# A change to a kernel

A Trainium2 kernel in Tile. Each change is traced through the code before it is run; then its result is given, and at the end why.

## The inputs

From the reference program:

~~~python
D_MODEL = 1024
BATCH = 1
SEQ = 512
DEPTH = 2
CHUNK = 64
N_EVEN = (DEPTH + 1) // 2
N_ODD = DEPTH // 2
EPS = 1e-6
POOL_WIDTH = D_MODEL // 2
POOL_WINDOWS = (2, 4, 8, 16)
POOL_N_GROUPS = len(POOL_WINDOWS)
POOL_GROUP = POOL_WIDTH // POOL_N_GROUPS
ATT_HEAD_DIM = 64
ATT_HEADS = (D_MODEL // 2) // ATT_HEAD_DIM
ATT_WIDTH = ATT_HEADS * ATT_HEAD_DIM
ATT_PREV_CHUNKS = 8
REL_CLIP = 256
MIX_IN = POOL_WIDTH + 3 * ATT_WIDTH
MIX_OUT = POOL_WIDTH + ATT_WIDTH
SSM_EXPAND = 2
SSM_D_INNER = SSM_EXPAND * D_MODEL
SSM_HEAD_DIM = 64
SSM_HEADS = SSM_D_INNER // SSM_HEAD_DIM
SSM_GROUPS = 8
SSM_HEADS_PER_GROUP = SSM_HEADS // SSM_GROUPS
SSM_D_STATE = 128
SSM_D_CONV = 4
SSM_CONV_DIM = SSM_D_INNER + 2 * SSM_GROUPS * SSM_D_STATE
SSM_IN = SSM_D_INNER + SSM_CONV_DIM + SSM_HEADS
DT_MIN = 0.001
DT_MAX = 0.1
MOE_GROUPS = 4
MOE_EXPERTS_PER_GROUP = 8
MOE_EXPERTS = MOE_GROUPS * MOE_EXPERTS_PER_GROUP
MOE_TOP_K = 2
MOE_D_FF = D_MODEL // 8
N_EVEN_2 = (DEPTH + 1) // 2
def setup_inputs(seed=0):
    out = dict(first_inputs(seed))
    for name, value in second_inputs(seed + 1).items():
        if name != "x":
            out[name + "_2"] = value
    return out
def setup_inputs(seed=0):
    import zlib
    import numpy as np
    out = dict(_drawn_inputs(seed))
    spreads = {}
    factors = {'pool_scale': 3.438,
     'rel_bias': 4.537,
     'ssm_conv_b': 5.634,
     'ssm_norm_w': 2.728,
     'moe_b_group': 6.864,
     'moe_b_expert': 6.677,
     'ev_q_norm_2': 8.0,
     'ev_k_norm_2': 8.0,
     'ev_v_norm_2': 3.865,
     'od_a_re_2': 64.0,
     'od_log_dt_2': 18.171,
     'od_b_re_2': 29.136,
     'od_b_im_2': 28.168,
     'od_c_re_2': 29.672,
     'od_c_im_2': 29.168,
     'ffn_conv_b_2': 3.437,
     'od_a_im_2': 6.325}
    for name, (base, spread) in spreads.items():
        noise = np.random.default_rng([zlib.crc32(name.encode()), seed]).standard_normal(out[name].shape)
        drawn = base * np.exp(spread * noise) if base else spread * noise
        out[name] = __import__('jax').numpy.asarray(drawn.astype(out[name].dtype))
    for name, factor in factors.items():
        out[name] = (out[name] * factor).astype(out[name].dtype)
    return out
~~~

## The kernel

This version passes the check below. Parts that the changes do not touch are left out, as marked.

~~~python
import math
from contextlib import ExitStack
import numpy as np
import concourse.bass as bass
import concourse.tile as tile
from concourse import mybir
F32 = mybir.dt.float32
F32R = mybir.dt.float32r
I32 = mybir.dt.int32
AF = mybir.ActivationFunctionType
ALU = mybir.AluOpType
PSUM = bass.MemoryType.PSUM
DRAM = bass.MemoryType.DRAM
ADD, MUL, SUB, MAX, MIN = ALU.add, ALU.mult, ALU.subtract, ALU.max, ALU.min
T = 512
EPS = 1e-6
CAP = 128
MOE_W = 4
ENG = [mybir.EngineType.PE, mybir.EngineType.DVE, mybir.EngineType.Activation, mybir.EngineType.Pool]
def _pack(w):
    k, n = w.shape
    return np.ascontiguousarray(
        w.reshape(k // 128, 128, n // 128, 128).transpose(2, 1, 0, 3)).reshape(n // 128, 128, k)
def _pack_tail(w):
    k, n = w.shape
    return np.ascontiguousarray(w.reshape(k // 128, 128, n).transpose(1, 0, 2)).reshape(128, k // 128 * n)
def _col(v):
    return v.reshape(-1, 128).T
def _padcol(v):
    return np.concatenate([v.reshape(-1, 1), np.zeros((128 - v.size, 1), np.float32)])
_COLS = {}
def layout(i):
# ... lines 33 to 35 left out
    at = 0
    def col(name, m):
        nonlocal at
        _COLS[name] = (at, m.shape[1])
        at += m.shape[1]
        cols.append(m)
# ... lines 42 to 61 left out
    col("qg", np.tile(f["ev_q_norm_2"][0], 2).reshape(128, 1))
    col("kg", np.tile(f["ev_k_norm_2"][0], 2).reshape(128, 1))
# ... lines 64 to 95 left out
    def pair(v):
        return v.reshape((32, 2, 64) + v.shape[2:]).transpose((1, 2, 0) + tuple(range(3, v.ndim + 1)))
# ... lines 98 to 106 left out
def build(tc, A, out, dbg=None, upto=None, cap=CAP):
    with ExitStack() as ctx:
        _build(ctx, tc, A, out, dbg or {}, upto, cap)
def _build(ctx, tc, A, out, dbg, upto, cap):
    nc = tc.nc
    V, S, G, PE = nc.vector, nc.scalar, nc.gpsimd, nc.tensor
    def pool(stack, name, **kw):
        return stack.enter_context(tc.tile_pool(name=name, bufs=1, reuse_waits="tile", **kw))
# ... lines 115 to 119 left out
    def tl(p, shape, tag, bufs=1, dt=F32):
        return p.tile(list(shape), dt, name=tag, tag=tag, bufs=bufs)
    def f_(tag="f", bufs=8, n=T):
        return tl(fp, [128, n], tag, bufs)
    phase = {}
    def ps_(tag="ps", bufs=3):
        return tl(pp if tag in ("ps", "pm") else phase["px"], [128, T], tag, bufs)
    def dump(name, aps):
        if name in dbg:
            for c, ap in enumerate(aps):
                nc.sync.dma_start(dbg[name][c], ap)
    cols = tl(cp, A["cols"].shape, "cols")
    nc.scalar.dma_start(cols, A["cols"])
    def C(name, j=0, n=1):
        o = _COLS[name][0]
        return cols[:, o + j:o + j + n]
# ... lines 136 to 141 left out
    G.iota(jp, pattern=[[1, 128]], base=0, channel_multiplier=-1)
    ident = tl(cp, [128, 128], "ident")
    V.tensor_scalar(ident, jp, 0.0, None, op0=ALU.is_equal)
    before = tl(cp, [128, 128], "before")
    V.tensor_scalar(before, jp, 0.0, None, op0=ALU.is_gt)
# ... lines 147 to 163 left out
    def split(src, hi, lo, scale=None):
        if scale is None:
            S.activation(hi, src, AF.Copy)
            V.tensor_tensor(lo, src, hi.bitcast(F32), op=SUB)
        else:
            S.activation(hi, src, AF.Copy, scale=scale)
            V.scalar_tensor_tensor(lo, src, scale, hi.bitcast(F32), op0=MUL, op1=SUB)
    def hl(p, bufs, src=None, scale=None):
        hi = tl(p, [128, T], "hi", bufs, F32R)
        lo = tl(p, [128, T], "lo", bufs, F32R)
        if src is not None:
            split(src, hi, lo, scale)
        return hi, lo
    def wload(src, n, parts=1):
        w = tl(wp, [128, 1024], "w", 3)
        nc.sync.dma_start(w[:, :n] if parts == 1 else w[:, :n].rearrange("p (a k) -> p a k", a=parts), src)
        wh = tl(wp, [128, 1024], "wh", 2, F32R)
        wl = tl(wp, [128, 1024], "wl", 2, F32R)
        split(w[:, :n], wh[:, :n], wl[:, :n])
        return wh, wl
    first = []
    def ahead(*srcs):
        first.extend(wload(*s) for s in srcs)
    def lin(src, acts, m=128, ps=None):
# ... lines 188 to 191 left out
        while k < nk:
            n = min(8, nk - k)
            wh, wl = first.pop(0) if first else wload(src[:, k * m:(k + n) * m], n * m)
            for j in range(n):
                h, l = acts[k + j]
                a, b = wh[:, j * m:(j + 1) * m], wl[:, j * m:(j + 1) * m]
                last = k + j == nk - 1
                PE.matmul(ps[:m], a, h, start=(k + j == 0), stop=False)
                PE.matmul(ps[:m], a, l, start=False, stop=False)
                PE.matmul(ps[:m], b, h, start=False, stop=last)
            k += n
        return ps
    def newton(v, n, tag):
        i = tl(fp, [128, n], tag + "i", 2, I32)
        V.tensor_scalar(i, v.bitcast(I32), 1, None, op0=ALU.logical_shift_right)
        y = tl(fp, [128, n], tag + "y", 2)
        V.tensor_scalar(y.bitcast(I32), i, -1.0, float(0x5f3759df), op0=MUL, op1=ADD)
        t = tl(fp, [128, n], tag + "t", 2)
        for _ in range(3):
            V.tensor_tensor(t, y, y, op=MUL)
            V.scalar_tensor_tensor(t, t, -0.5, v, op0=MUL, op1=MUL)
            V.scalar_tensor_tensor(y, t, 1.5, y, op0=ADD, op1=MUL)
        return y
    def sumsq(srcs, scale=None):
        acc = f_("acc", 1)
        for c, x in enumerate(srcs):
# ... lines 218 to 222 left out
            if c:
                V.tensor_tensor(acc, acc, q, op=ADD)
        st = ps_("pm", 2)
        for i in range(4):
            PE.matmul(st[:, i:i + 1], acc[:, i * 128:(i + 1) * 128], ones[:, 0:1], start=True, stop=True)
        return st
    def rstd_of(st, n=1024.0, eps=EPS, w=4, tag="rs"):
        v = tl(fp, [128, w], tag + "v", 2)
        V.tensor_scalar(v, st[:, :w], 1.0 / n, eps, op0=MUL, op1=ADD)
        return newton(v, w, tag)
    def bcast(y, tag="rb", bufs=1, p_=None):
        p = ps_("pm", 2)
        for i in range(4):
            PE.transpose(p[:, i * 128:(i + 1) * 128], y[:, i:i + 1].to_broadcast([128, 128]), ident)
        if tag is None:
            return p
        r = tl(p_ or fp, [128, T], tag, bufs)
        S.activation(r, p, AF.Copy)
        return r
    cact = tl(cp, [128, 8], "cact")
    S.activation(cact, C("c", 0, 8), AF.Silu)
    mods = [tl(cp, [128, 48], f"mod{l}") for l in range(2)]
    def modulate(l, seg, st):
        o = slice(seg * 8, seg * 8 + 8)
        V.tensor_tensor(mods[l][:, o], st[:, :8], C(f"ada_b{l}", seg * 8, 8), op=ADD)
        if seg in (1, 4):
            n = C(f"n1_{l}", 0, 8) if seg == 1 else C(f"n2_{l}", 0, 8)
            V.scalar_tensor_tensor(mods[l][:, o], mods[l][:, o], 1.0, n, op0=ADD, op1=MUL)
    def ada(l, seg, eng, p, bufs=2, lag=0):
# ... lines 252 to 263 left out
        for _ in range(lag):
            yield
        st = ps_("pm", 2)
        for j in range(8):
            PE.matmul(st[:, j:j + 1], acc[:, j * 128:(j + 1) * 128], ones[:, 0:1], start=True, stop=True)
        modulate(l, seg, st)
        yield
    def ada_now(l, seg, p):
# ... lines 272 to 279 left out
        rs = f_()
        S.activation(rs, r, AF.Copy)
        st = ps_("pm", 2)
        for j in range(4):
            PE.matmul(st[:, j:j + 5:4], rs[:, j * 128:(j + 1) * 128], sel, start=True, stop=True)
        modulate(l, seg, st)
    def chain(*gens):
        for g in gens:
            yield from g
    def step(g, n=1):
        for _ in range(n):
            next(g, None)
    def drain(g):
        for _ in g:
            pass
    def mod(l, seg, c):
        return mods[l][:, seg * 8 + c:seg * 8 + c + 1]
    def norm_mod(l, p, bufs, rb=None):
        if rb is None:
            rb = bcast(rstd_of(sumsq(xs)))
        acts = []
        for c in range(8):
            t = f_()
            V.scalar_tensor_tensor(t, xs[c], mod(l, 1, c), rb, op0=MUL, op1=MUL)
            h, lo = hl(p, bufs)
            S.activation(h, t, AF.Identity, bias=mod(l, 0, c))
            V.scalar_tensor_tensor(lo, t, mod(l, 0, c), h.bitcast(F32), op0=ADD, op1=SUB)
            acts.append((h, lo))
        return acts
    def residual(l, seg, c, ps):
        V.scalar_tensor_tensor(xs[c], ps, mod(l, seg, c), xs[c], op0=MUL, op1=ADD)
    def v_rows(vT, vt, c):
        p = ps_("pm", 2)
        for j in range(4):
            PE.transpose(p[:, j * 128:(j + 1) * 128], vT[:, j * 128:(j + 1) * 128], ident)
        V.tensor_copy(vt[:, :, c * 128:(c + 1) * 128], p.rearrange("p (j f) -> p j f", j=4))
    def attend(ap, c, qT, kT, vt, biases, o):
        def values(i, pts):
            for j in range(i + 1):
                for h in range(2):
                    f = (2 * c + h) * 64
                    PE.matmul(o[64 * h:64 * h + 64, i * 128:(i + 1) * 128], vt[:, j, f:f + 64],
                              pts[h][:, j * 128:(j + 1) * 128], start=(j == 0), stop=(j == i))
        late = None
        for i in range(4):
            w = 128 * (i + 1)
            pts = []
            for h in range(2):
                pb = 64 * h
                sp = ps_("pa", 2)
                PE.matmul(sp[:, :w], qT[pb:pb + 64, i * 128:w], kT[pb:pb + 64, :w], start=True, stop=True)
                s = tl(ap, [128, T], "S", 2)
                m = tl(ap, [128, 4], "m", 6)
# ... lines 333 to 340 left out
                V.tensor_scalar(s[:, :w], s[:, :w], m[:, 3:4], None, op0=MUL)
                tp = ps_("pm", 2)
                for j in range(i + 1):
                    PE.transpose(tp[:, j * 128:(j + 1) * 128], s[:, j * 128:(j + 1) * 128], ident)
                pt = tl(ap, [128, T], "PT", 4)
                S.activation(pt[:, :w], tp[:, :w], AF.Copy)
                pts.append(pt)
            if late:
# ... lines 349 to 351 left out
    def mixer0(rb):
        with ExitStack() as st:
# ... lines 354 to 366 left out
            def pooled(g):
                ps = ps_()
                PE.matmul(ps, pw[:, g], ys[g], start=True, stop=True)
                mixed[g] = hl(op, 12, ps, C("psc", g))
            for g in range(4):
                w = 2 << g
                u = f_()
                S.activation(u, lin(A["w_mi"][g], acts), AF.Copy)
                cur = u
                for e in range(g + 1):
# ... lines 377 to 391 left out
            for c in range(4):
# ... lines 393 to 396 left out
                q = tl(ap, [128, T], "q", 2)
                S.activation(q, lq, AF.Copy, scale=0.125)
                k = tl(ap, [128, T], "k", 2)
                S.activation(k, lin(A["w_mi"][8 + c], acts), AF.Copy)
                v = f_()
                S.activation(v, lin(A["w_mi"][12 + c], acts), AF.Copy)
                v_rows(v, vt, c)
                o = ps_("po", 1)
# ... lines 405 to 423 left out
    desc = tl(cp, [128, 8], "desc")
    G.iota(desc, pattern=[[-1, 8]], base=8, channel_multiplier=0, allow_small_or_imprecise_dtypes=True)
    io = tl(cp, [128, 128], "io")
    G.iota(io, pattern=[[1, 128]], base=0, channel_multiplier=0, allow_small_or_imprecise_dtypes=True)
    tok = tl(cp, [128, 4], "tok")
    G.iota(tok, pattern=[[128, 4]], base=0, channel_multiplier=1, allow_small_or_imprecise_dtypes=True)
    srows = tl(dp, [512, 1024], "srows")
    srows2 = tl(dp, [1024, 1024], "srows2")
    pp_d = tl(dp, [2, 8, 128, T], "pp_d")
    def ple_proj(l, p):
# ... lines 434 to 440 left out
        for n in range(8):
# ... lines 442 to 444 left out
            t = f_()
            S.activation(t, lin(A[f"w_pp{l}"][n], acts), AF.Copy, scale=0.5)
            nc.sync.dma_start(pp_d[l, n], t)
            yield
    def moe(l, mp):
        with ExitStack() as st:
# ... lines 451 to 471 left out
            lT = tl(ep, [128, T], "lT")
            S.activation(lT, lp, AF.Copy)
            lq = ps_("pm", 2)
            for i in range(4):
                PE.matmul(lq[:, i * 36:(i + 1) * 36], lT[:, i * 128:(i + 1) * 128], fold, start=True, stop=True)
            lg = tl(ep, [128, 4, 36], "lg")
            V.tensor_tensor(lg, lq[:, :144].rearrange("p (i e) -> p i e", i=4),
                            br[:, None, :].to_broadcast([128, 4, 36]), op=ADD)
            def b3(a, n):
                return a[:, :, None].to_broadcast([128, 4, n])
            def first_max(v, n, tag):
                m = tl(ep, [128, 4], tag + "m")
                V.tensor_reduce(m, v, axis=mybir.AxisListType.X, op=MAX)
                o = tl(ep, [128, 4, n], tag + "o")
                V.tensor_tensor(o, v, b3(m, n), op=ALU.is_ge)
                d = desc[:, 8 - n:][:, None, :].to_broadcast([128, 4, n])
                V.tensor_tensor(o, o, d, op=MUL)
                k = tl(ep, [128, 4], tag + "k")
                V.tensor_reduce(k, o, axis=mybir.AxisListType.X, op=MAX)
                V.tensor_tensor(o, o, b3(k, n), op=ALU.is_equal)
                return m, o
# ... lines 493 to 519 left out
            rp = ps_("pa", 2)
            PE.matmul(rp[:, 0:128], before, both.rearrange("p i e -> p (i e)"), start=True, stop=False)
            for i in range(3):
                n = 3 - i
                PE.matmul(rp[:, 32 * (i + 1):128].rearrange("p (n e) -> p n e", n=n), ones,
                          both[:, i:i + 1, :].to_broadcast([128, n, 32]), start=False, stop=(i == 2))
            off = tl(ep, [128, 32], "off")
            V.tensor_tensor_scan(off, ones[:, 0:32], cn[:, 0:32], 0.0, op0=MUL, op1=ADD)
# ... lines 528 to 551 left out
            for i in range(4):
                for q in range(2):
                    p = ps_("pm", 2)
                    for c in range(4):
                        PE.transpose(p[:, c * 128:(c + 1) * 128], h2[4 * q + c][:, i * 128:(i + 1) * 128], ident)
                    S.activation(hr[i][:, q * 512:(q + 1) * 512], p, AF.Copy)
                nc.sync.dma_start(srows[i * 128:(i + 1) * 128], hr[i])
            ti = tl(ep, [128, 8], "ti", 1, I32)
# ... lines 560 to 563 left out
            P = tl(ep, [128, 8, 128], "hh", 2, F32R).bitcast(F32)
            V.tensor_tensor(P, io[:, None, :].to_broadcast([128, 8, 128]), pf[:, :, None].to_broadcast([128, 8, 128]),
                            op=ALU.is_equal)
            Q = tl(ep, [128, 2, 4, 8], "Q")
# ... lines 568 to 579 left out
            for t in range(8):
                g = yr[t]
                G.indirect_dma_start(out=g, out_offset=None, in_=srows,
                                     in_offset=bass.IndirectOffsetOnAxis(ap=at[:, t:t + 1], axis=0),
                                     bounds_check=511, oob_is_err=False)
                for q in range(2):
                    p = ps_("pm", 2)
                    for c in range(4):
                        PE.transpose(p[:, c * 128:(c + 1) * 128], g[:, (4 * q + c) * 128:(4 * q + c + 1) * 128], ident)
                    o = hT[:, 4 * q:4 * q + 4, t * 128:(t + 1) * 128]
                    pv = p.rearrange("p (c t) -> p c t", c=4)
                    if q:
                        S.activation(o, pv, AF.Copy)
                    else:
                        V.tensor_copy(o, pv)
# ... lines 595 to 598 left out
            def weights(src):
                ws = [tl(mp, [128, 1024], "we", MOE_W) for _ in range(2)] + [tl(wp, [128, 1024], "w", 3)]
                for n in range(3):
                    nc.sync.dma_start(ws[n], src[:, n * 1024:(n + 1) * 1024])
                return ws
            def second(w2, hd, v):
                for q in range(2):
                    p = ps_()
                    for c in range(4):
                        PE.matmul(p[:, c * 128:(c + 1) * 128], w2[:, (4 * q + c) * 128:(4 * q + c + 1) * 128], hd,
                                  start=True, stop=True)
                    o = yT[q][:, :, bass.ds(v, 128)]
                    pv = p.rearrange("p (c t) -> p c t", c=4)
                    if q:
                        S.activation(o, pv, AF.Copy)
                    else:
                        V.tensor_copy(o, pv)
            def place(w, e):
                return nc.values_load(ow[0:1, w, e], engines=ENG, min_val=0, max_val=1024)
            def begin(e):
                v = place(0, slice(e, e + 1))
                ws = weights(A["w_ex"][l, e])
                hh = tl(ep, [128, 8, 128], "hh", 2, F32R)
                hl_ = tl(ep, [128, 8, 128], "hl", 2, F32R)
                win = hT[:, :, bass.ds(v, 128)]
                S.activation(hh, win, AF.Copy)
                G.tensor_tensor(hl_, win, hh.bitcast(F32), op=SUB)
                return ws, v, hh, hl_
            turn = [0]
            def halves(w):
                p, n = (ep, 1) if turn[0] % 3 == 2 else (wp, 2)
                turn[0] += 1
                wh = tl(p, [128, 1024], "wh", n, F32R)
                wl = tl(p, [128, 1024], "wl", n, F32R)
                split(w, wh, wl)
                return wh, wl
            def turned(hd):
                p = ps_("pm", 2)
                PE.transpose(p[:, 0:128], hd, ident)
                ht = tl(ep, [128, 128], "ht", 2)
                S.activation(ht, p[:, 0:128], AF.Copy)
                return ht
            late, now = None, begin(0)
# ... lines 642 to 681 left out
            for t in range(8):
                g = hr[t]
                for q in range(2):
                    p = ps_("pm", 2)
                    for c in range(4):
                        PE.transpose(p[:, c * 128:(c + 1) * 128], yT[q][:, c, t * 128:(t + 1) * 128], ident)
                    if q:
                        S.activation(g[:, 512:], p, AF.Copy)
                    else:
                        V.tensor_copy(g[:, :512], p)
                nc.sync.dma_start(srows2[t * 128:(t + 1) * 128], g)
            for i in range(4):
                for a in range(2):
                    G.indirect_dma_start(out=hr[4 * a + i], out_offset=None, in_=srows2,
                                         in_offset=bass.IndirectOffsetOnAxis(ap=pi_[:, a, i:i + 1], axis=0),
                                         bounds_check=1023, oob_is_err=False)
                S.activation(hr[i], hr[i], AF.Copy, scale=wt[:, 0, i:i + 1])
                V.scalar_tensor_tensor(hr[i], hr[4 + i], wt[:, 1, i:i + 1], hr[i], op0=MUL, op1=ADD)
            for c in range(8):
# ... lines 701 to 722 left out
    def mixer1(upto):
        with ExitStack() as st:
# ... lines 725 to 733 left out
            with ExitStack() as s2:
# ... lines 735 to 746 left out
                nc.scalar.dma_start(acs_d, acs)
                tp = ps_("pm", 2)
                for i in range(4):
                    PE.transpose(tp[:, i * 64:i * 64 + 32], dt[:, i * 128:(i + 1) * 128], ident[:32, :32])
# ... lines 751 to 757 left out
            def conv(ci, bufs):
                ps = lin(A["w_si"][16 + ci], acts)
                c = tl(ap, [128, T], "cv", bufs)
                S.activation(c, ps, AF.Identity, scale=hw[:, 3, ci:ci + 1], bias=hw[:, 4, ci:ci + 1])
                for d in (1, 2, 3):
                    V.scalar_tensor_tensor(c[:, d:], ps[:, :T - d], hw[:, 3 - d, ci:ci + 1], c[:, d:], op0=MUL, op1=ADD)
                t = f_()
                S.activation(t, c, AF.Tanh)
                V.scalar_tensor_tensor(c, t, 1.0, c, op0=ADD, op1=MUL)
                return c
# ... lines 768 to 770 left out
            for g in range(8):
# ... lines 772 to 775 left out
                X = [conv(2 * g + j, 4) for j in range(2)]
                bp = ps_("pm", 2)
                for i in range(4):
                    PE.transpose(bp[:, i * 128:(i + 1) * 128], Bt[:, i * 128:(i + 1) * 128], ident)
# ... lines 780 to 782 left out
                for i in range(4):
                    xp = ps_("pm", 2)
                    for j in range(2):
                        PE.transpose(xp[:, j * 128:(j + 1) * 128], X[j][:, i * 128:(i + 1) * 128], ident)
                    V.tensor_tensor(xd[:, i], xp[:, :256].rearrange("p (r d) -> p r d", r=4),
                                    dr[:, i, 0, 4 * g:4 * g + 4][:, :, None].to_broadcast([128, 4, 64]), op=MUL)
                last = bc.rearrange("p r (i t) -> p i r t", i=4)[:, :, :, 127]
                de = tl(ap, [128, 4, 4], "de", 2)
                V.tensor_tensor(de, last, dr[:, :, 1, 4 * g:4 * g + 4], op=SUB)
                S.activation(de, de, AF.Exp)
                dl = tl(ap, [128, 4, 4], "dl", 2)
                S.activation(dl, last, AF.Exp)
                yp = [ps_("py", 2) for _ in range(2)]
                prev = None
                for i in range(4):
                    tk = slice(i * 128, (i + 1) * 128)
                    cbp = ps_("pa", 1)
                    PE.matmul(cbp[:, :128], Bt[:, tk], Ct[:, tk], start=True, stop=True)
                    cb = tl(ap, [128, 128], "cb", 2)
                    V.tensor_tensor(cb, cbp[:, :128], upto_m, op=MUL)
                    M = tl(ap, [128, 4, 128], "M", 1)
                    for r in range(4):
                        V.tensor_scalar(M[:, r], bc[:, r, tk], dr[:, i, 1, 4 * g + r:4 * g + r + 1], 0.0,
                                        op0=SUB, op1=MIN)
                    S.activation(M, M, AF.Exp)
                    V.tensor_tensor(M, M, cb[:, None, :].to_broadcast([128, 4, 128]), op=MUL)
                    if i:
                        cs = tl(ap, [128, 4, 128], "cs", 1)
                        S.activation(cs, bc[:, :, tk], AF.Exp)
                        V.tensor_tensor(cs, cs, Ct[:, None, tk].to_broadcast([128, 4, 128]), op=MUL)
                    o = [yp[r // 2][64 * (r % 2):64 * (r % 2) + 64, tk] for r in range(4)]
                    for rr in ((0, 1), (2, 3)):
                        for r in rr:
                            PE.matmul(o[r], xd[:, i, r], M[:, r], start=True, stop=(i == 0))
                        if i:
                            for r in rr:
                                PE.matmul(o[r], prev[:, r], cs[:, r], start=False, stop=True)
                    if i < 3:
                        xe = tl(ap, [128, 4, 64], "xe", 1)
                        V.tensor_tensor(xe, xd[:, i], de[:, i][:, :, None].to_broadcast([128, 4, 64]), op=MUL)
                        sp = ps_("pa", 1)
                        PE.matmul(sp[:, :256], Br[:, i], xe.rearrange("p r d -> p (r d)"), start=True, stop=True)
                        spv = sp[:, :256].rearrange("p (r d) -> p r d", r=4)
                        nx = tl(ap, [128, 4, 64], "st", 2)
                        if i == 0:
                            V.tensor_copy(nx, spv)
                        else:
                            V.tensor_tensor(nx, prev, dl[:, i][:, :, None].to_broadcast([128, 4, 64]), op=MUL)
                            V.tensor_tensor(nx, nx, spv, op=ADD)
                        prev = nx
                gs = []
                for j in range(2):
                    c = 2 * g + j
                    y = tl(ap, [128, T], "y", 2)
                    V.scalar_tensor_tensor(y, X[j], C("sD", c), yp[j], op0=MUL, op1=ADD)
                    zp = lin(A["w_si"][c], acts)
                    t = f_()
                    S.activation(t, zp, AF.Tanh, scale=0.5)
                    V.scalar_tensor_tensor(t, t, 1.0, zp, op0=ADD, op1=MUL)
                    V.tensor_tensor(y, y, t, op=MUL)
                    gs.append(y)
                rb = bcast(rstd_of(sumsq(gs), 256.0, 4 * EPS), None)
                for j in range(2):
                    V.scalar_tensor_tensor(gs[j], gs[j], C("snw", 2 * g + j), rb, op0=MUL, op1=MUL)
                    outs.append(hl(op, 10, gs[j]))
                step(ag, 5)
                if g % 4 == 3:
                    if g == 7:
                        drain(ag)
                    for n in range(8):
                        residual(1, 2, n, lin(A["w_so"][n][:, 1024 * (g // 4):], outs))
                    outs = []
        dump("xm1", xs)
    k_d = tl(dp, [64, 16, 240], "k_d")
    t_d = tl(dp, [8, 16, 64, 128], "t_d")
    w_d = tl(dp, [128, 32, 2, 128], "w_d")
    v_d = tl(dp, [128, 32, 2, 128], "v_d")
    tab_d = tl(dp, [128, 3, 32, 64], "tab_d")
    u_d = tl(dp, [64, 16, 8, 64], "u_d")
    y_d = tl(dp, [64, 16, 8, 64], "y_d")
    def s5_factors(op, ap):
        od = tl(ap, [128, 3, 32], "od")
        nc.scalar.dma_start(od, A["od_s"])
        lr, li = od[:, 0], od[:, 1]
        def n_(tag, shape=(128, 32), p=ap):
            return tl(p, shape, tag)
        def tt(o, a, b, op):
            V.tensor_tensor(o, a, b, op=op)
        ki = tl(ap, [128, 32], "s_ki", 1, I32)
        kf, q, q2 = n_("s_kf"), n_("s_q"), n_("s_q2")
        def reduce(r, unit, parts):
            V.tensor_scalar(ki, r, 1.0 / unit, None, op0=MUL)
            V.tensor_copy(kf, ki)
            for c in parts:
                V.scalar_tensor_tensor(r, kf, -c, r, op0=MUL, op1=ADD)
        def series(o, z, cs):
            V.tensor_scalar(o, z, cs[-1], cs[-2], op0=MUL, op1=ADD)
            for c in cs[-3::-1]:
                V.tensor_tensor(o, o, z, op=MUL)
                V.tensor_scalar(o, o, c, None, op0=ADD)
        def exp_of(o, z):
            V.tensor_scalar(z, z, -87.0, 88.0, op0=MAX, op1=MIN)
            reduce(z, math.log(2.0), (0.693359375, -2.1219444e-4))
            series(o, z, [1.0 / math.factorial(n) for n in range(11)])
            V.tensor_scalar(ki, kf, 127.0, 8388608.0, op0=ADD, op1=MUL)
            V.tensor_tensor(o, o, ki.bitcast(F32), op=MUL)
        dt = n_("s_dt")
        exp_of(dt, od[:, 2])
        mag, ph = n_("s_mag", p=op), n_("s_ph")
        tt(ph, lr, dt, MUL)
        exp_of(mag, ph)
        tt(ph, li, dt, MUL)
        reduce(ph, math.pi / 2, (1.5703125, 4.8351287841796875e-4, 3.139164786504813e-7))
        sn, cn = n_("s_sn"), n_("s_cn")
        tt(q2, ph, ph, MUL)
        series(sn, q2, [(-1.0) ** n / math.factorial(2 * n + 1) for n in range(8)])
        tt(sn, sn, ph, MUL)
        series(cn, q2, [(-1.0) ** n / math.factorial(2 * n) for n in range(9)])
        V.tensor_scalar(ki, ki, 3, None, op0=ALU.bitwise_and)
        V.tensor_copy(kf, ki)
        ec, es = n_("s_ec"), n_("s_es")
        for e, n in ((ec, 0.0), (es, 1.0)):
            V.tensor_scalar(e, kf, n, None, op0=ALU.is_equal)
            V.tensor_scalar(q, kf, n + 2.0, None, op0=ALU.is_equal)
            tt(e, e, q, SUB)
        pw = n_("s_pw", (128, 32, 9, 2), op)
        uc, us = n_("s_uc", p=op), n_("s_us", p=op)
        tt(uc, cn, ec, MUL)
        tt(q, sn, es, MUL)
        tt(uc, uc, q, SUB)
        tt(us, sn, ec, MUL)
        tt(q, cn, es, MUL)
        tt(us, us, q, ADD)
        ar, ai = n_("s_ar"), n_("s_ai")
        tt(ar, uc, mag, MUL)
        tt(ai, us, mag, MUL)
        den, t = n_("s_den"), n_("s_t")
        tt(den, lr, lr, MUL)
        tt(t, li, li, MUL)
        tt(den, den, t, ADD)
        V.reciprocal(den, den)
        nr, cr, ci = n_("s_nr"), n_("s_cr", p=op), n_("s_ci", p=op)
        V.tensor_scalar(nr, ar, -1.0, None, op0=ADD)
        tt(cr, nr, lr, MUL)
        tt(t, ai, li, MUL)
        tt(cr, cr, t, ADD)
        tt(cr, cr, den, MUL)
        tt(ci, ai, lr, MUL)
        tt(t, nr, li, MUL)
        tt(ci, ci, t, SUB)
        tt(ci, ci, den, MUL)
        V.memset(pw[:, :, 0, 0], 1.0)
        V.memset(pw[:, :, 0, 1], 0.0)
        for m in range(1, 9):
            p0, p1 = pw[:, :, m - 1, 0], pw[:, :, m - 1, 1]
            tt(pw[:, :, m, 0], p0, ar, MUL)
            tt(t, p1, ai, MUL)
            tt(pw[:, :, m, 0], pw[:, :, m, 0], t, SUB)
            tt(pw[:, :, m, 1], p0, ai, MUL)
            tt(t, p1, ar, MUL)
            tt(pw[:, :, m, 1], pw[:, :, m, 1], t, ADD)
        for _ in range(3):
            tt(mag, mag, mag, MUL)
            tt(q, us, us, MUL)
            tt(us, uc, us, MUL)
            tt(us, us, us, ADD)
            tt(uc, uc, uc, MUL)
            tt(uc, uc, q, SUB)
        z = n_("s_z", (128, 112))
        V.memset(z, 0.0)
        for c in range(8):
            nc.scalar.dma_start(k_d.rearrange("g c m -> (g c) m")[c * 128:(c + 1) * 128, 0:112], z)
        return pw, uc, us, mag, cr, ci
    def s5_setup(ap, pw, uc, us, mag, cr, ci):
        def tt(o, a, b, op):
            G.tensor_tensor(o, a, b, op=op)
        for q in range(8):
            gq = slice(4 * q, 4 * q + 4)
            om = tl(ap, [128, 4, 4, 16], "s_om", 2)
            G.dma_start(om, A["od_m"][:, :, gq])
            x = tl(ap, [128, 4, 9, 16], "s_x")
            def cmul(re, im, pr, pi_, mr, mi, x, nmi=None):
                tt(re, pr, mr, MUL)
                tt(x, pi_, mi, MUL)
                tt(re, re, x, SUB)
                tt(im, pr, mi if nmi is None else nmi, MUL)
                tt(x, pi_, mr, MUL)
                tt(im, im, x, ADD if nmi is None else SUB)
            def wide(a, shape):
                return a[:, :, :, None].to_broadcast(shape)
            bb = tl(ap, [128, 2, 4, 16], "s_bb", 2)
            xb = tl(ap, [128, 4, 16], "s_xb")
            csh = [128, 4, 16]
            cmul(bb[:, 0], bb[:, 1], cr[:, gq, None].to_broadcast(csh), ci[:, gq, None].to_broadcast(csh),
                 om[:, 0], om[:, 1], xb)
            gsh, vsh = [128, 4, 8, 16], [128, 4, 9, 16]
            gr, gi_ = tl(ap, gsh, "s_gr", 2), tl(ap, gsh, "s_gi", 2)
            cmul(gr, gi_, wide(pw[:, gq, 0:8, 0], gsh), wide(pw[:, gq, 0:8, 1], gsh),
                 bb[:, 0, :, None, :].to_broadcast(gsh), bb[:, 1, :, None, :].to_broadcast(gsh), x[:, :, 0:8])
            vr, vi = tl(ap, vsh, "s_vr", 2), tl(ap, vsh, "s_vi", 2)
            G.tensor_scalar(xb, om[:, 3], -1.0, 0.0, op0=MUL, op1=ADD)
            cmul(vr, vi, wide(pw[:, gq, :, 0], vsh), wide(pw[:, gq, :, 1], vsh),
                 om[:, 2, :, None, :].to_broadcast(vsh), om[:, 3, :, None, :].to_broadcast(vsh), x,
                 xb[:, :, None, :].to_broadcast(vsh))
            for a, v in ((0, vr), (1, vi)):
                G.dma_start(v_d[:, gq, a].rearrange("p g (m c) -> p g m c", c=16), v[:, :, 1:9])
            tb = tl(ap, [128, 3, 4, 64], "s_tab")
            xt = x.rearrange("p a b c -> p (a b c)").rearrange("p (a c) -> p a c", a=4)
            G.tensor_copy(tb[:, 0, :, 0], uc[:, gq])
            G.tensor_copy(tb[:, 1, :, 0], us[:, gq])
            for b in range(6):
                n = 1 << b
                sh = [128, 4, n]
                cmul(tb[:, 0, :, n:2 * n], tb[:, 1, :, n:2 * n], tb[:, 0, :, n - 1:n].to_broadcast(sh),
                     tb[:, 1, :, n - 1:n].to_broadcast(sh), tb[:, 0, :, 0:n], tb[:, 1, :, 0:n], xt[:, :, 0:n])
            G.tensor_copy(tb[:, 2], mag[:, gq, None].to_broadcast([128, 4, 64]))
            G.memset(tb[:, 2, :, 0:1], 0.0)
            G.dma_start(tab_d[:, :, gq], tb)
            yield
            for h in range(2):
                p = ps_("pm", 2)
                for g in range(2):
                    for a, m in ((0, gr), (1, gi_)):
                        PE.transpose(p[:, (2 * g + a) * 128:(2 * g + a + 1) * 128],
                                     m[:, 2 * h + g].rearrange("p l c -> p (l c)"), ident)
                w = tl(ap, [128, 2, 2, 128], "s_w", 1)
                S.activation(w.rearrange("p g a m -> p (g a m)"), p, AF.Copy)
                g0 = 4 * q + 2 * h
                for l in range(8):
                    nc.scalar.dma_start(w_d[16 * (7 - l):16 * (7 - l) + 16, g0:g0 + 2], w[16 * l:16 * l + 16])
            for ab in range(2):
                pr = slice(64 * ab, 64 * ab + 64)
                p = ps_("pm", 2)
                for e in range(4):
                    o = p[:16, e * 128:(e + 1) * 128]
                    PE.matmul(o, bb[pr, 0, e], vr[pr, e, 0:8].rearrange("p m c -> p (m c)"), start=True, stop=False)
                    PE.matmul(o, bb[pr, 1, e], vi[pr, e, 0:8].rearrange("p m c -> p (m c)"), start=False, stop=True)
                k = tl(ap, [16, 4, 128], "s_k", 1)
                S.activation(k.rearrange("p g m -> p (g m)"), p[:16], AF.Copy)
                g0 = 8 * q + ab
                nc.scalar.dma_start(k_d[g0:g0 + 7:2, :, 112:240].rearrange("g c m -> c g m"), k)
            yield
        for t in range(8):
            nc.scalar.dma_start(t_d[t], k_d[:, :, 112 - 16 * t:240 - 16 * t].rearrange("g c m -> c g m"))
    def mixer3():
        with ExitStack() as st:
            phase["px"] = pool(st, "px3", space=PSUM)
            ap = pool(st, "mix3")
            hp = pool(st, "h3")
            bp = pool(st, "s5")
            rb = bcast(rstd_of(sumsq(xs)))
            us, U, acts = [], [], []
            for c in range(8):
                u = tl(ap, [128, 8, 64], f"u{c}")
                V.scalar_tensor_tensor(u.rearrange("p t j -> p j t"), xs[c].rearrange("p (j t) -> p j t", t=8),
                                       C("nm_1", c), rb.rearrange("p (j t) -> p j t", t=8), op0=MUL, op1=MUL)
                nc.sync.dma_start(u_d[8 * c:8 * c + 8].rearrange("g c t j -> (g c) (t j)"), u.rearrange("p t j -> p (t j)"))
                us.append(u)
                if c % 2:
                    q = c // 2
                    x = tl(bp, [128, 16, 64], f"U{q}")
                    for t in range(8):
                        (nc.scalar if t % 2 else nc.sync).dma_start(x[16 * t:16 * t + 16], u_d[16 * q:16 * q + 16, :, t].rearrange("g c j -> c g j"))
                    U.append(x)
            def states(q):
                w = tl(bp, [128, 8, 2, 128], "w5", 4)
                G.dma_start(w, w_d[:, 8 * q:8 * q + 8])
                tb = tl(bp, [128, 3, 8, 64], "tab", 2)
                G.dma_start(tb, tab_d[:, :, 8 * q:8 * q + 8])
                s = []
                for a in range(2):
                    p = ps_()
                    for e in range(8):
                        for ab in range(2):
                            PE.matmul(p[64 * ab:64 * ab + 64, e * 64:e * 64 + 64], w[:, e, a, 64 * ab:64 * ab + 64],
                                      U[q][:, 2 * e + ab], start=True, stop=True)
                    s.append(p)
                tr, ti, rr = (tb[:, i].rearrange("p g j -> p (g j)") for i in range(3))
                X = tl(bp, [128, 2, 8, 64], "X", 2)
                V.memset(X[:, :, :, 0:1], 0.0)
                b, m = [], []
                for a in range(2):
                    b.append(tl(bp, [128, T], f"b{a}", 2))
                    m.append(tl(bp, [128, T], f"m{a}", 1))
                    V.tensor_tensor(b[a], s[a], tr, op=MUL)
                    V.tensor_tensor(m[a], s[1 - a], ti, op=MUL)
                    V.tensor_tensor(b[a], b[a], m[a], op=SUB if a else ADD)
                    V.tensor_tensor_scan(b[a], rr, b[a], 0.0, op0=MUL, op1=ADD)
                for a in range(2):
                    o = X[:, a, :, 1:]
                    v = [y.rearrange("p (g j) -> p g j", g=8)[:, :, :63] for y in (b[0], b[1], m[a])]
                    V.tensor_tensor(o, v[a], tb[:, 0, :, :63], op=MUL)
                    V.tensor_tensor(v[2], v[1 - a], tb[:, 1, :, :63], op=MUL)
                    V.tensor_tensor(o, o, v[2], op=ADD if a else SUB)
                return X
            def outputs(q, X):
                tm = tl(bp, [128, 16, 128], "w5", 4)
                G.dma_start(tm, t_d[:, :, 16 * q:16 * q + 16].rearrange("t c g m -> (t c) g m"))
                v = tl(bp, [128, 8, 2, 128], "w5", 4)
                G.dma_start(v, v_d[:, 8 * q:8 * q + 8])
                for ab in range(2):
                    pr = slice(64 * ab, 64 * ab + 64)
                    p = ps_("py", 2)
                    for e in range(8):
                        o = p[:, e * 64:e * 64 + 64]
                        PE.matmul(o, tm[:, 2 * e + ab], U[q][:, 2 * e + ab], start=True, stop=False)
                        for a in range(2):
                            PE.matmul(o, v[pr, e, a], X[pr, a, e], start=False, stop=(a == 1))
                    y = tl(bp, [128, T], "y5", 2)
                    S.activation(y, p, AF.Copy)
                    g0 = 16 * q + ab
                    for t in range(8):
                        (nc.scalar if t % 2 else nc.sync).dma_start(
                            y_d[g0:g0 + 15:2, :, t].rearrange("g c j -> c g j"),
                            y[16 * t:16 * t + 16].rearrange("p (g j) -> p g j", g=8))
                for c in (2 * q, 2 * q + 1):
                    y = f_()
                    nc.sync.dma_start(y, y_d[8 * c:8 * c + 8].rearrange("g c t j -> (g c) (t j)"))
                    V.scalar_tensor_tensor(y, us[c].rearrange("p t j -> p (t j)"), C("sd", c), y, op0=MUL, op1=ADD)
                    if "s5" in dbg:
                        nc.sync.dma_start(dbg["s5"][c], y)
                    S.activation(y, y, AF.Gelu_apprx_tanh)
                    acts.append(hl(hp, 8, y))
            X = [states(0)]
            for q in range(4):
                if q < 3:
                    X.append(states(q + 1))
                outputs(q, X[q])
            for n in range(8):
                pa = lin(A["w_gl"][n], acts)
                pb = lin(A["w_gl"][8 + n], acts)
                t = f_()
                S.activation(t, pb, AF.Tanh, scale=0.5)
                V.scalar_tensor_tensor(t, t, 1.0, pa, op0=ADD, op1=MUL)
                xv = xs[n].rearrange("p (j t) -> p j t", t=8)
                V.scalar_tensor_tensor(xv, t.rearrange("p (t j) -> p j t", t=8), 0.5, xv, op0=MUL, op1=ADD)
        dump("b2m1", xs)
    nck_d = tl(dp, [8, T], "nck_d")
    def mixer2(sp):
        with ExitStack() as st:
            phase["px"] = pool(st, "px2", space=PSUM)
            hp = pool(st, "h2")
            ap = pool(st, "mix2")
            ahead((A["w_et"], 64), (A["w_ei"][8], 1024))
            s1 = sumsq(xs)
            r1 = rstd_of(s1, tag="ra")
            acts, fw = [], []
            for c in range(8):
                V.tensor_scalar(xs[c], xs[c], C("fin", c), None, op0=MUL)
                acts.append(hl(hp, 12, xs[c], C("nm_0", c)))
            s2 = sumsq(xs)
            v2 = tl(fp, [128, 4], "v2")
            V.tensor_tensor(v2, r1, r1, op=MUL)
            V.tensor_tensor(v2, v2, s2[:, :4], op=MUL)
            r2 = rstd_of(v2, tag="rc")
            r12 = tl(fp, [128, 4], "r12")
            V.tensor_tensor(r12, r1, r2, op=MUL)
            rb1 = bcast(r1)
            rb = bcast(r12, "rb2", 1, ap)
            for c in range(8):
                V.tensor_tensor(xs[c], xs[c], rb1, op=MUL)
            dump("xf", xs)
            fps = lin(A["w_et"], acts, m=8)
            with ExitStack() as s2:
                lp = pool(s2, "lse2")
                fg = tl(lp, [8, T], "fg")
                V.tensor_tensor(fg, fps[:8], rb[:8], op=MUL)
                V.tensor_scalar(fg, fg, C("bfg")[:8], None, op0=ADD)
                l1 = log1pexp(fg, 8, lp, "ls")
                V.scalar_tensor_tensor(fg, fg, 0.0, l1, op0=MIN, op1=SUB)
                on = tl(lp, [8, T], "on")
                V.memset(on, 1.0)
                cs = tl(lp, [8, T], "cs")
                V.tensor_tensor_scan(cs, on, fg, 0.0, op0=MUL, op1=SUB)
                nc.scalar.dma_start(nck_d, cs)
            vt = tl(ap, [128, 4, T], "vt")
            gk = tl(ap, [128, 1], "gk")
            V.scalar_tensor_tensor(gk, C("kg"), 0.125, C("qg"), op0=MUL, op1=MUL)
            mixed = [None] * 8
            for c in range(4):
                qk = []
                st_ = ps_("pm", 2)
                for a in range(2):
                    t = tl(ap, [128, T], "qk", 3)
                    V.tensor_tensor(t, lin(A["w_ei"][8 + 4 * a + c], acts), rb, op=MUL)
                    q = f_()
                    S.activation(q, t, AF.Square)
                    for i in range(4):
                        PE.matmul(st_[:, 8 * a + 2 * i:8 * a + 2 * i + 2], q[:, i * 128:(i + 1) * 128], blk2,
                                  start=True, stop=True)
                    qk.append(t)
                y = rstd_of(st_, 64.0, EPS, 16, "rq")
                ye = tl(ap, [128, 16, 64], "ye", 1)
                S.activation(ye, y[:, :, None].to_broadcast([128, 16, 64]), AF.Copy)
                for a in range(2):
                    p = ps_("pm", 2)
                    for i in range(4):
                        e = ye[:, 8 * a + 2 * i:8 * a + 2 * i + 2].rearrange("p a b -> p (a b)")
                        PE.transpose(p[:, i * 128:(i + 1) * 128], e, ident)
                    if a:
                        V.scalar_tensor_tensor(qk[a], qk[a], gk, p, op0=MUL, op1=MUL)
                    else:
                        V.tensor_tensor(qk[a], qk[a], p, op=MUL)
                v = f_()
                V.tensor_tensor(v, lin(A["w_ei"][16 + c], acts), rb, op=MUL)
                v_rows(v, vt, c)
                o = ps_("po", 1)
                bs = []
                for h in (2 * c, 2 * c + 1):
                    b = tl(ap, [128, T], "bias", 2)
                    nc.scalar.dma_start(b, nck_d[h:h + 1].to_broadcast([128, T]))
                    bd = tl(ap, [128, 4, 128], "biasd", 2)
                    G.tensor_tensor(bd, b.rearrange("p (i t) -> p i t", i=4),
                                    cmask[:, None, :].to_broadcast([128, 4, 128]), op=ADD)
                    def bias(i, b=b, bd=bd):
                        r = [(0, 128 * i, b[:, :128 * i])] if i else []
                        return r + [(128 * i, 128 * (i + 1), bd[:, i])]
                    bs.append(bias)
                attend(ap, c, qk[0], qk[1], vt, bs, o)
                mixed[4 + c] = hl(hp, 12, o)
            ws = tl(ap, [128, 4, 128], "ws")
            nc.scalar.dma_start(ws, A["w_sp"])
            V.tensor_tensor(ws, ws, upto_m[:, None, :].to_broadcast([128, 4, 128]), op=MUL)
            bs = tl(ap, [128, 4, 128], "bs")
            nc.scalar.dma_start(bs, A["b_sp"].partition_broadcast(128))
            ys = []
            for g in range(4):
                v = f_()
                V.tensor_tensor(v, lin(A["w_ei"][4 + g], acts), rb, op=MUL)
                S.activation(v, v, AF.Gelu_apprx_tanh)
                p = ps_("pm", 2)
                for i in range(4):
                    PE.transpose(p[:, i * 128:(i + 1) * 128], v[:, i * 128:(i + 1) * 128], ident)
# ... lines 1216 to 1220 left out
                r = rstd_of(s_, 128.0, EPS, 4, "rg")
                vr = f_()
                V.tensor_tensor(vr.rearrange("p (i c) -> p i c", i=4), p.rearrange("p (i c) -> p i c", i=4),
                                r[:, :, None].to_broadcast([128, 4, 128]), op=MUL)
                u = f_()
# ... lines 1226 to 1228 left out
                for i in range(4):
                    PE.matmul(sv[:, i * 128:(i + 1) * 128], vr[:, i * 128:(i + 1) * 128], ws[:, g], start=True, stop=True)
                y = tl(ap, [128, T], "gy", 2)
                V.scalar_tensor_tensor(y.rearrange("p (i t) -> p i t", i=4), sv.rearrange("p (i t) -> p i t", i=4),
# ... lines 1233 to 1276 left out
    def ple(l):
        with ExitStack() as st:
            hp = pool(st, f"hp{l}")
            pr = [tl(hp, [128, T], f"pp{n}") for n in range(8)]
            for n in range(8):
                nc.sync.dma_start(pr[n], pp_d[l, n])
            hq = pool(st, f"hq{l}")
            acts = [hl(hq, 8, xs[c]) for c in range(8)]
            rb = bcast(rstd_of(sumsq(xs)))
            for n in range(8):
                t = f_()
                V.tensor_tensor(t, lin(A[f"w_pg{l}"][n], acts), rb, op=MUL)
                S.activation(t, t, AF.Tanh, scale=0.5)
                V.scalar_tensor_tensor(t, t, 1.0, pr[n], op0=ADD, op1=MUL)
                V.tensor_tensor(xs[n], xs[n], t, op=ADD)
        dump(f"b2p{l}", xs)
# ... lines 1293 to 1330 left out
def kernel(**inputs):
    import concourse.bacc as bacc
    from concourse.bass_utils import run_bass_kernel_spmd
    nc = bacc.Bacc("TRN2", target_bir_lowering=False, num_devices=1)
    arrays, aps = {}, {}
    for name, a in layout(inputs).items():
        arrays[f"in_{name}_dram"] = a
        aps[name] = nc.dram_tensor(f"in_{name}_dram", a.shape, mybir.dt.from_np(a.dtype), kind="ExternalInput").ap()
    out = nc.dram_tensor("out_0_dram", (8, 128, T), F32, kind="ExternalOutput").ap()
# ... lines 1340 to 1345 left out
~~~

## The check

Each version is built for the chip and then run in the instruction-level simulator with its race detector on. The run must end, and the outputs must be finite and agree with the reference within bounds. A version can fail by a data race, a semaphore race, a deadlock, NaN or inf, wrong values, a read of memory that it has not written, or a refusal by the build. The simulator fills memory that was never written with NaN and refuses most reads of bytes that still belong to an earlier tile. Tile gives a tile its slot at its first write; tiles of one tag take their slots in the order in which the code first writes them, while other ready work may be reordered; a deadlock over slots is found when the kernel is built. The race detector takes semaphore waits and drains, with what follows from them, as order. Queue order serves between TensorE's matmuls and transposes, except in the row-tile case below; on another engine it does not order a compute instruction's write after an earlier compute instruction's read, whatever the distance. It also counts as data races, when nothing orders them, two engines on one PSUM bank and 32-partition quadrant, reads included; two matmuls from different row tiles of one tiling mode into one bank and quadrant; and two Pool instructions in which different Q7 cores both read or both write the same 16 partitions, the cores being counted from each operand's start partition. A wait on an engine's compute instruction covers its earlier compute instructions. Most reads of SBUF or PSUM bytes last written under another tensor's name are refused, padding included.

## Change 1, to the kernel above

~~~diff
--- before.py
+++ after.py
@@ -970,7 +970,9 @@
                 tt(im, im, x, ADD if nmi is None else SUB)
             def wide(a, shape):
                 return a[:, :, :, None].to_broadcast(shape)
-            bb = tl(ap, [128, 2, 4, 16], "s_bb", 2)
+            bf = tl(ap, [128, 144], "s_bb", 2)
+            G.memset(bf[:, 128:], 0.0)
+            bb = bf[:, 0:128].rearrange("p (a e c) -> p a e c", a=2, e=4)
             xb = tl(ap, [128, 4, 16], "s_xb")
             csh = [128, 4, 16]
             cmul(bb[:, 0], bb[:, 1], cr[:, gq, None].to_broadcast(csh), ci[:, gq, None].to_broadcast(csh),
@@ -1010,17 +1012,19 @@
                 g0 = 4 * q + 2 * h
                 for l in range(8):
                     nc.scalar.dma_start(w_d[16 * (7 - l):16 * (7 - l) + 16, g0:g0 + 2], w[16 * l:16 * l + 16])
+            k = tl(ap, [128, 2, 128], "s_k", 1)
             for ab in range(2):
+                p = ps_("pm", 2)
                 pr = slice(64 * ab, 64 * ab + 64)
-                p = ps_("pm", 2)
-                for e in range(4):
-                    o = p[:16, e * 128:(e + 1) * 128]
-                    PE.matmul(o, bb[pr, 0, e], vr[pr, e, 0:8].rearrange("p m c -> p (m c)"), start=True, stop=False)
-                    PE.matmul(o, bb[pr, 1, e], vi[pr, e, 0:8].rearrange("p m c -> p (m c)"), start=False, stop=True)
-                k = tl(ap, [16, 4, 128], "s_k", 1)
-                S.activation(k.rearrange("p g m -> p (g m)"), p[:16], AF.Copy)
-                g0 = 8 * q + ab
-                nc.scalar.dma_start(k_d[g0:g0 + 7:2, :, 112:240].rearrange("g c m -> c g m"), k)
+                for a, m in ((0, vr), (1, vi)):
+                    for e in range(4):
+                        PE.matmul(p[32 * e:32 * e + 32, 0:128],
+                                  bf[pr, (4 * a + e) * 16:(4 * a + e) * 16 + 32],
+                                  m[pr, e, 0:8].rearrange("p m c -> p (m c)"), start=(a == 0), stop=(a == 1))
+                S.activation(k[:, ab], p[:, 0:128], AF.Copy)
+            for e in range(4):
+                g0 = 8 * q + 2 * e
+                nc.scalar.dma_start(k_d[g0:g0 + 2, :, 112:240].rearrange("g c m -> c g m"), k[32 * e:32 * e + 16])
             yield
         for t in range(8):
             nc.scalar.dma_start(t_d[t], k_d[:, :, 112 - 16 * t:240 - 16 * t].rearrange("g c m -> c g m"))
~~~

### Trace

1. The diff, hunk by hunk, all inside `s5_setup`.
- Hunk 1: tag `s_bb` (bufs 2) becomes the flat tile `bf` [128, 144] in place of [128, 2, 4, 16]. A new `G.memset(bf[:, 128:], 0.0)` is added, and `bb` becomes a view of columns 0:128.
- Hunk 2a: tag `s_k` becomes [128, 2, 128], made once per `q`, where it was [16, 4, 128] once per `ab`.
- Hunk 2b: the matmuls into the `pm` tile `p` write `p[32e:32e+32, 0:128]` from a 32-column window of `bf`. The loop order is `a` outside, `e` inside, with `start=(a == 0)` and `stop=(a == 1)`.
- Hunk 2c: `S.activation(k[:, ab], p[:, 0:128], AF.Copy)` evacuates all 128 partitions.
- Hunk 2d: four stores per `q` go into `k_d[g0:g0+2, :, 112:240]` from `k[32e:32e+16]`.

2. Does the view `bb` keep its layout? The rearrange with a=2, e=4 gives c = 128/8 = 16, so element (a, e, c) is column 64a + 16e + c. This equals (4a+e)·16 + c, the start of the matmul window. `bb[:, 0]` is columns 0:64 and `bb[:, 1]` is columns 64:128. The first `cmul` writes both in full on all 128 partitions, and the later `bb[:, 0, :, None, :]` broadcasts read the same bytes as before.

3. Is every byte of the window written under the name `s_bb`? The windows are:
- a=0: e=0 reads 0:32, e=3 reads 48:80.
- a=1: e=0 reads 64:96, e=2 reads 96:128, e=3 reads 112:144.

The last window ends exactly at the width 144. Columns 128:144 come from the memset, which sits inside the `q` loop. So q=0 (first slot), q=1 (second slot) and q=2 to 7 (reused slots) each write their own tail. No read passes column 144, so no padding is touched.

4. The memset and its neighbours on Pool. Before it comes `x = tl(...)` with no instruction, and the `G.dma_start(om, ...)`. After it comes `tt(re, pr, mr, MUL)` into `bb[:, 0]`.
- The memset spans partitions 0 to 127 from partition 0, as do the `cmul` operands. Q7 core k therefore handles partitions 16k to 16k+15 in each instruction, and no two different cores share 16 partitions.
- Its bytes (columns 128:144) are disjoint from the `cmul` outputs, and SBUF is legal for GpSimd.
- It is now the first write of `bf`, so it takes the slot. At q=2 it needs the release of the q=0 tile, whose last readers are the q=0 matmuls. Those need only q=0 Pool results and `pm` slots, both traced earlier, so no cycle forms.

5. Which values land in rows 0 to 15 of each quadrant? A matmul gives out[m, n] = Σ_k lhsT[k, m]·rhs[k, n], so output partition 32e+m depends only on window column m. For m < 16 that column is `bb[pr, a, e, m]`. The sum over a is `bb[pr,0,e]ᵀ vr[pr,e,0:8] + bb[pr,1,e]ᵀ vi[pr,e,0:8]`, the old pair of matmuls. Rows 16 to 31 hold the neighbouring group's columns, or zeros at a=1, e=3, times `vr` or `vi`. These rows are finite products of written data and no store reads them.

6. Do the four interleaved groups clear each other's written-bits? The Trainium skill, "PSUM — Partial Sum Buffer", states that a first matmul clears the bits of the bank only on the 32-partition quadrants it writes, and that groups in different quadrants of one bank are independent.
- Trip a=0: e=0 clears and writes quadrant 0, e=1 quadrant 1, e=2 quadrant 2, e=3 quadrant 3. Each writes exactly 32 partitions from a multiple of 32.
- Trip a=1: each matmul finds bits set on columns 0:128 of its own quadrant and adds.

The page warns against two groups open at once in one bank and quadrant that both start. Each quadrant here receives one start per `p`.

7. Are the operands legal for TensorE? The stationary operand is [64, 32] fp32, starting at partition 0 (ab=0) or 64 (ab=1). Its byte offsets are multiples of 64, so it is element-aligned. The moving operand is [64, 128] from the same start partition. The output is [32, 128], 512 B within one bank, starting at partitions 0, 32, 64, 96. The Trainium skill, "TensorE: Matmul & The Clock Gate", gives 0/32/64/96 as the tile positions, with the column tile set by the output's start partition, and reports a measured 4×4 packing. That page also notes a hardware bug marked "not supported" for quadrant 3 in its `xbus_sel` table. It places that field on LDWEIGHTS and MATMUL for trn1 only, and the 4×4 packing uses the column position 96. The stated rule admits e=3, and this is the least-exercised operand of the change.

8. Can two row tiles meet in one bank and quadrant? `p = ps_("pm", 2)` stays inside the `ab` loop. All eight matmuls into one `p` use the same `pr`, hence one row tile. The rows 0:64 and rows 64:128 groups write different tiles. If both are live they hold different banks. If the second reuses the first's slot, it waits for the release, which follows the ScalarE read, which follows the matmuls. The same chain separates these matmuls from the `h` loop transposes and any other `pm` user. The count stays at four `pm` tiles per `q`.

9. The evacuation. `p[:, 0:128]` covers partitions 0 to 127, and e=0..3 wrote 0:32, 32:64, 64:96 and 96:128 over columns 0:128. Nothing unwritten is read, and columns 128:512 are untouched. ScalarE is the only reader, and it depends on all eight writers through the tile's history.

10. Does `k_d` receive the same groups? The old mapping: `g0 = 8q+ab` with `g0:g0+7:2` gives g = 8q + ab + 2e. The new mapping: `g0 = 8q+2e`, g = g0 + ab, since the second dim of `k` is `ab`.
- q=0, e=0 writes groups 0 and 1.
- q=3, e=2 writes groups 28 and 29.
- q=7, e=3 writes groups 62 and 63, within 64.

The destination "c g m" is [16, 2, 128], and the source `k[32e:32e+16]` is [16, 2, 128] with partitions in dim 0. Every group is written once, on columns 112:240, disjoint from the zero fill of 0:112.

11. The `s_k` slot, bufs 1. Both `k[:, 0]` and `k[:, 1]` are written before the four stores in trace order. At q+1 the first copy waits for the release after those four DMAs complete, and they depend on nothing later. The removed per-`ab` tile carried only this kind of release wait. The final `t_d` copies read `k_d` from the same ACT queue. Queue order does not order a DMA's read after an earlier DMA's write, so the ordering comes from Tile's dependency on the DRAM tile `k_d`, which records each of the 32 new stores.

12. Space. `s_bb` grows from 512 to 576 B per slot, two slots. `s_k` shrinks from 2048 to 1024 B per partition. The net is a reduction. The caller of `s5_setup` and the making of its pool are left out.

13. Weighing. No step found a fault in the values, the written-bits, the initialisation, the slots or the ordering. The riskiest new access is the window 112:144 at a=1, e=3, closed by `G.memset(bf[:, 128:], 0.0)`. Next is the output at partition 96, where a build refusal is the remaining possibility, although the tile-position rule admits it. The forecast is that the version passes.

Verdict before the run: it passes the check (chance of passing: 80 in 100).

### Result

The version passed the check.

## Why change 1 passed

A near version failed with a data race:

~~~text
PsumBankConflict: PSUM bank conflict (core 0): PE WRITE(pm_15566) and the earlier PE WRITE(pm_15566) both use PSUM bank 0, partitions 0-31, and nothing orders them: the earlier instruction is PE instruction #6779 and engine PE is only synchronized with PE instructions through #6768. PSUM collision: two Tensor Engine matmuls from different row tiles (stationary operands at SBUF partitions 0 and 64, tiling mode 64x32) write the same PSUM bank quadrant (partitions 0-31 and 0-31) without ordering. The PE array runs different row tiles of one tiling mode concurrently; on trn2 this is NRT error 1004 (PSUM_COLLISION) at 4 or more fp32 columns per matmul and silently wrong sums at 1-2 columns.
[cut]
~~~

From that version to this one:

~~~diff
--- before.py
+++ after.py
@@ -1013,14 +1013,14 @@
                 for l in range(8):
                     nc.scalar.dma_start(w_d[16 * (7 - l):16 * (7 - l) + 16, g0:g0 + 2], w[16 * l:16 * l + 16])
-            p = ps_("pm", 2)
+            k = tl(ap, [128, 2, 128], "s_k", 1)
             for ab in range(2):
+                p = ps_("pm", 2)
                 pr = slice(64 * ab, 64 * ab + 64)
                 for a, m in ((0, vr), (1, vi)):
                     for e in range(4):
-                        PE.matmul(p[32 * e:32 * e + 32, ab * 128:(ab + 1) * 128],
+                        PE.matmul(p[32 * e:32 * e + 32, 0:128],
                                   bf[pr, (4 * a + e) * 16:(4 * a + e) * 16 + 32],
                                   m[pr, e, 0:8].rearrange("p m c -> p (m c)"), start=(a == 0), stop=(a == 1))
-            k = tl(ap, [128, 2, 128], "s_k", 1)
-            S.activation(k.rearrange("p g m -> p (g m)"), p[:, 0:256], AF.Copy)
+                S.activation(k[:, ab], p[:, 0:128], AF.Copy)
             for e in range(4):
                 g0 = 8 * q + 2 * e
~~~

The change packs four output groups into the four quadrants of one PSUM bank, and `ab` selects the TensorE row tile: `bf[pr, ...]` starts at partition 0 for ab=0 and at 64 for ab=1. The line that keeps it right is `p = ps_("pm", 2)` inside the `ab` loop, as in the kernel before the change. The eight matmuls into one `p` share one `pr`. The two row tiles write different tiles: two live tiles hold different banks, and a reused slot waits for the release after the ScalarE read of its earlier tile.

The near version made `p` once, above the loop, and separated the row tiles only by columns, `ab * 128:(ab + 1) * 128`. Its message names two PE writes to the same tile `pm_15566`, bank 0, partitions 0-31, with stationary operands at partitions 0 and 64, in tiling mode 64x32. That fits the e=0 matmuls of ab=0 and ab=1; which `a` is not named. The rule stands in the message and in the Trainium skill, "PSUM — Partial Sum Buffer": different row tiles of one tiling mode may not write one bank and quadrant at once, whatever the columns. The two agree: error 1004 at 4 or more fp32 columns, and these matmuls write 128. The passing version on a chip: not run.

The trace in hindsight. Step 8 decided it: it asked whether two row tiles meet in one bank and quadrant, and closed with `p = ps_("pm", 2)` inside the `ab` loop, the line the near version had moved out. The result settles the doubt of steps 7 and 13: the build accepts the output at partitions 96:128. Whether that column position runs right on a chip: not run. The pass also agrees with step 3 (columns 128:144 written by the memset) and step 6 (one start per quadrant). Step 12 noted that the caller of `s5_setup` and its pool are left out; step 8 covered the `pm` tiles that a caller may trace at the `yield`s only under "any other `pm` user", and step 4 did not name them.

To carry over. When a change packs small matmuls into one PSUM tile, list the start partition of each stationary operand: matmuls from different row tiles of one tiling mode that write one bank and quadrant need separate PSUM tiles or something that orders them, such as a wait or an explicit drain, because different columns of the same bank and quadrant do not keep them apart.
